# A change to a kernel

A Trainium2 kernel in Tile. Each change is traced through the code before it is run; then its result is given, and at the end why.

## The inputs

From the reference program:

~~~python
D_MODEL = 1024
BATCH = 1
SEQ = 1024
DEPTH = 1
HEAD_DIM = 64
W_FOX = (D_MODEL * 3 // 8) // HEAD_DIM * HEAD_DIM
N_HEADS_FOX = W_FOX // HEAD_DIM
CONV_CH = D_MODEL // 4
W_DIL = D_MODEL - W_FOX - CONV_CH
N_HEADS_DIL = W_DIL // HEAD_DIM
DILATION_PAIRS = ((128, 1), (512, 4), (2048, 16))
CONV_K = 31
FFN_CONV_K = 3
D_FF = ((8 * D_MODEL // 3 + 127) // 128) * 128
Q_BLOCK = 128
EPS = 1e-6
OFF_QA = 0
OFF_KA = OFF_QA + W_FOX
OFF_VA = OFF_KA + W_FOX
OFF_FA = OFF_VA + W_FOX
OFF_QB = OFF_FA + N_HEADS_FOX
OFF_KB = OFF_QB + W_DIL
OFF_VB = OFF_KB + W_DIL
OFF_GV = OFF_VB + W_DIL
OFF_GG = OFF_GV + CONV_CH
N_IN = OFF_GG + CONV_CH
kernel_name = 'hybrid_fox_dilated_conformer_convffn'
_first_inputs = setup_inputs
_narrow_inputs = setup_inputs
~~~

The reference program's inputs, by name, type and shape:

~~~text
x: float32 [1, 1024, 1024]
ln1_g: float32 [1, 1024]
w_in: float32 [1, 1024, 2822]
b_forget: float32 [1, 6]
g_out_fox: float32 [1, 384]
g_out_dil: float32 [1, 384]
conv_w: float32 [1, 31, 256]
conv_b: float32 [1, 256]
cnorm_g: float32 [1, 256]
cnorm_b: float32 [1, 256]
w_o: float32 [1, 1024, 1024]
ln2_g: float32 [1, 1024]
w_up: float32 [1, 1024, 5632]
ffn_conv_w: float32 [1, 3, 5632]
ffn_conv_b: float32 [1, 5632]
w_down: float32 [1, 2816, 1024]
g_final: float32 [1024]
~~~

## The kernel

This version passes the check below. Parts that the changes do not touch are left out, as marked.

~~~python
from itertools import chain
from contextlib import ExitStack, nullcontext
import concourse.bass as bass
import concourse.tile as tile
from concourse import mybir
from concourse._compat import with_exitstack
F32 = mybir.dt.float32
F32R = mybir.dt.float32r
BF16 = mybir.dt.bfloat16
AF = mybir.ActivationFunctionType
ALU = mybir.AluOpType
PSUM = bass.MemoryType.PSUM
P = 128
S = 1024
D = 1024
DT = D // P
NT = S // P
HALF = 512
NFOX = 6
NPAIR = 3
DFF = 2816
NFF = DFF // P
EPS = 1e-6
BIG = 1e30
WS = (2, 2, 0.6, 2, 0.6, 2, 0.6, 2)
WT = (1.4, 1.0, 1.8, 1.4, 1.4, 1.4, 2.2, 0.2)
TOTAL = sum(WS) + sum((n // 2 + 1) * w for n, w in enumerate(WT))
# ... lines 28 to 40 stand in the diff
C_FB = C_FW + 3 * 44
C_BF = C_FB + 44
N_PAR = C_BF + NFOX
@with_exitstack
def hybrid_trunk(ctx: ExitStack, tc: tile.TileContext, xT, par, win, wvf, wo, wup, wdn,
                 tri, ident, dtab, outT):
    nc = tc.nc
    V, A, G, T = nc.vector, nc.scalar, nc.gpsimd, nc.tensor
    cp = ctx.enter_context(tc.tile_pool(name="cp", bufs=1))
    wp = ctx.enter_context(tc.tile_pool(name="wp", bufs=4))
    ap_ = ctx.enter_context(tc.tile_pool(name="ap", bufs=16))
    dram = ctx.enter_context(tc.tile_pool(name="dram", bufs=1, space=bass.MemoryType.DRAM))
    A.preload_act_table_set("natural_log_exp_and_others")
    prm = cp.tile([P, N_PAR], F32, name="prm")
    onf = cp.tile([P, P], F32, name="onf")
    V.memset(onf, 1.0)
    epst = cp.tile([P, 1], F32, name="epst")
    V.memset(epst, EPS)
    def ln_exp_set():
        tc.keep_in_program_order(A.preload_act_table_set("natural_log_exp_and_others"))
    def col(c):
        return prm[:, c:c + 1]
    def act_tile(name, dt=F32R):
        return ap_.tile([P, S], dt, tag="act", name=name, bufs=16)
    def pair_tile(name, shape=None, dt=F32R):
        return ap_.tile(shape or [P, S], dt, tag="pair", name=name, bufs=8)
    def load_w(src, kt, name, hi_eng=None, lo_eng=None):
        with tc.high_priority():
            raw = wp.tile([P, 4, P], F32, tag="raw", name=f"raw_{name}", bufs=2)
            nc.sync.dma_start(raw[:, 0:kt, :], src)
            hi = wp.tile([P, 4, P], F32R, tag="wh", name=f"wh_{name}", bufs=3)
            lo = wp.tile([P, 4, P], F32R, tag="wl", name=f"wl_{name}", bufs=3)
            if hi_eng is G:
                G.tensor_scalar(hi[:, 0:kt], raw[:, 0:kt], 1.0, 0.0, op0=ALU.mult, op1=ALU.add)
            elif hi_eng is V:
                V.tensor_copy(hi[:, 0:kt], raw[:, 0:kt])
            else:
                A.copy(hi[:, 0:kt], raw[:, 0:kt])
            (lo_eng or G).tensor_sub(lo[:, 0:kt], raw[:, 0:kt], hi[:, 0:kt].bitcast(F32))
        return [(hi[:, j, :], lo[:, j, :]) for j in range(kt)]
    def load_chunk(src, kt, name, **kw):
        w = []
        for k0 in range(0, kt, 4):
            n = min(4, kt - k0)
            w += load_w(src[:, k0:k0 + n, :], n, f"{name}_{k0}", **kw)
        return w
    def mm3(ps, w, x, sl, first, last, **kw):
        wh, wl = w
        xh, xl = x
        T.matmul(ps, lhsT=wh, rhs=xh[:, sl], start=first, stop=False, **kw)
        T.matmul(ps, lhsT=wh, rhs=xl[:, sl], start=False, stop=False, **kw)
        T.matmul(ps, lhsT=wl, rhs=xh[:, sl], start=False, stop=last, **kw)
# ... lines 93 to 98 left out
        for _ in gen:
            pass
    def mm_all(ps, ws, xs, sl):
        drain(mm_gen(ps, ws, xs, sl))
    def colsum(ps, *srcs):
        for n, o in enumerate(srcs):
            T.matmul(ps, lhsT=onf, rhs=o, start=n == 0, stop=n == len(srcs) - 1)
    def rsqrt(out, ps, n_mean, v, t):
        A.activation(t, ps, AF.Ln, scale=1.0 / n_mean, bias=epst)
        V.tensor_scalar(v, ps, -0.5 / n_mean, -0.5 * EPS, op0=ALU.mult, op1=ALU.add)
        A.activation(out, t, AF.Exp, scale=-0.5)
        V.tensor_mul(t, out, out)
        V.tensor_mul(t, t, v)
        V.scalar_tensor_tensor(out, t, 1.5, out, op0=ALU.add, op1=ALU.mult)
    HS = [slice(0, HALF), slice(HALF, S)]
    xh_ = [[], []]
    def X(e, i, sl=slice(0, HALF)):
        return xh_[i][e // 2][:, e % 2, sl]
    YORD = (6, 7, 0, 1, 2, 3, 4, 5)
    with ExitStack() as cb_:
        bp = cb_.enter_context(tc.tile_pool(name="bp", bufs=1))
# ... lines 120 to 123 left out
        trf = bp.tile([P, P], F32, tag="tr", name="trf", bufs=1)
# ... lines 125 to 134 left out
            return ps1.tile([P, HALF], F32, tag="sc", name=name, bufs=5)
        def pt_ps(name):
            return ps1.tile([P, HALF], F32, tag="sc", name=name, bufs=5)
# ... lines 138 to 141 left out
        order = (12, 14, 13, 15)
        xs = []
        acc = bp.tile([P, S], F32, tag="cbA", name="xacc", bufs=1)
        wq = [[], []]
        gps = [[mm_ps("gv0a"), mm_ps("gv0b")], [s_ps("gg0a"), s_ps("gg0b")]]
        sq = None
        for k in range(DT):
# ... lines 149 to 167 left out
            else:
                if k % 2 == 1:
                    sq = bp.tile([P, 2, S], F32, tag="VS", name=f"sq{k}", bufs=3)
# ... lines 171 to 174 left out
        r1b = cp.tile([P, S], F32, tag="rb", name="r1b", bufs=1)
# ... lines 176 to 179 left out
        for r in range(2):
            for to in range(2):
                src, dst = slice(64 * r, 64 * r + 64), slice(64 * to, 64 * to + 64)
# ... lines 183 to 222 left out
        for g in range(4):
            raw = sp_tile(f"wvr{g}", [P, 2, 390])
# ... lines 225 to 231 left out
        VS = [bp.tile([P, NT, 4, 64], F32R, tag="VS", name=f"VS{p}", bufs=3) for p in range(NPAIR)]
        gate_mul(0)
        taps = conv_taps(0)
        for t in range(NT):
            ps = (s_ps if t % 2 else mm_ps)(f"vps{t}")
            sl = slice(P * t, P * t + P)
# ... lines 238 to 244 left out
            for p in range(NPAIR):
                src = vf[:, P * p:P * p + P].rearrange("p (h d) -> p h d", d=64)
# ... lines 247 to 251 left out
        def proj_q(pr, out):
# ... lines 253 to 255 left out
            for i in range(2):
                ps = mm_ps(f"qps{pr}_{i}")
                yield from mm_gen(ps, w, xs, HS[i])
                qs = bp.tile([P, HALF], F32, tag="ev", name=f"qs{pr}_{i}", bufs=2)
# ... lines 260 to 278 left out
        def proj_v(pr, out):
# ... lines 280 to 283 left out
            def turn_v(i, vs):
# ... lines 285 to 287 left out
                src = tp.rearrange("p (t h d) -> p t h d", t=4, d=64)
# ... lines 289 to 307 left out
        def attention(pr, a, bias, fox, y, ahead):
            (QH, QL), (KH, KL), VSp = a["Q"], a["K"], a["V"]
            steps = [(i, h) for i in range(NT // 2) for h in range(2)]
            ws, todo = {}, []
            den = [bp.tile([P, 8], F32, tag="den", name=f"den{pr}_{f}", bufs=3) for f in range(2)]
            def scores(qi):
                nk = P * (qi + 1)
                qsl = slice(P * qi, nk)
# ... lines 316 to 351 left out
                row = bp.tile([8, P], F32, tag="tr", name=f"row{pr}_{f}", bufs=1)
                A.copy(row, tp[0:8, 0:P])
                nc.sync.dma_start(rdd[pr][f], row)
            def divide(i):
                r = bp.tile([P, 256], F32, tag="rdb", name=f"rdb{pr}_{i}", bufs=1)
                for h in range(2):
                    n = 4 * h + 2 * (i % 2)
                    src = rdd[pr][i // 2][n:n + 2].rearrange("(o a) s -> o (a s)", o=1)
# ... lines 360 to 376 left out
            def values(i, h, m, av, phl):
                for kk in range(2):
                    kt = 2 * m + kk
                    vt = VSp[:, kt, 2 * h:2 * h + 2, :].rearrange("p f d -> p (f d)")
                    full = m < i or kk == 0
                    o = av[:, 0:256] if full else av[:, P:256]
                    r = slice(256 * kk, 256 * kk + 256 if full else 384)
                    T.matmul(o, lhsT=vt, rhs=phl[0][:, r], start=kt == 0, stop=False)
                    T.matmul(o, lhsT=vt, rhs=phl[1][:, r], start=False, stop=kt == 2 * i + 1)
            def finish(i, h, m, av, phl):
                values(i, h, m, av, phl)
                if m < i:
                    return
                ro = slice(64 * h, 64 * h + 64)
                rx = slice(64 - 64 * h, 128 - 64 * h)
                tmp = bp.tile([P, 256], F32, tag="yt", name=f"yt{pr}_{i}_{h}", bufs=1)
                with tc.high_priority():
                    A.copy(tmp[ro], av[rx])
                    V.tensor_add(y[ro, 256 * i:256 * i + 256], av[ro], tmp[ro])
                if (i % 2, h) == (1, 1):
                    todo.pop()()
                    divide(i)()
                    a.get("half", lambda i: None)(i // 2)
# ... lines 400 to 429 left out
        at = {pr: {} for pr in range(6)}
# ... lines 431 to 434 left out
        ab, z, t2, pl_ = small("lf_a"), small("lf_z"), small("lf_t"), small("lf_p")
        V.tensor_scalar(ab, fgv, -1.0, None, op0=ALU.mult)
        V.tensor_tensor(ab, ab, fgv, op=ALU.min)
        A.activation(z, ab, AF.Exp)
        V.tensor_scalar(t2, z, 2.0, None, op0=ALU.add)
# ... lines 440 to 445 left out
        V.scalar_tensor_tensor(pl_, pl_, 1.0, z, op0=ALU.add, op1=ALU.mult)
        V.tensor_scalar(ab, fgv, 0.0, None, op0=ALU.min)
# ... lines 448 to 466 left out
        def decay(h):
            t = cp.tile([P, S], F32, tag="rb2", name=f"cb{h}", bufs=1) if h % 2 else \
                bp.tile([P, S], F32, tag="cbA", name=f"cb{h}", bufs=1)
            src = st["cd"][:, h, :].rearrange("(o t) s -> o t s", o=1)
            nc.sync.dma_start(t.rearrange("p (t s) -> p t s", s=P), src.broadcast_to([P, NT, P]))
            return t
        def conv_norm(i):
            q, both = [], []
            def add():
                both.append(bp.tile([P, HALF], F32, tag="ev", name=f"cs{i}", bufs=2))
                G.tensor_add(both[0], yc[0][:, HS[i]], yc[1][:, HS[i]])
# ... lines 478 to 483 left out
            def squares():
                for c in range(2):
                    q.append(bp.tile([P, HALF], F32, tag="ph" if c else "pl", name=f"cq{i}{c}", bufs=2))
                    A.activation(q[c], yc[c][:, HS[i]], AF.Square)
                G.tensor_add(q[0], q[0], q[1])
            def scale():
                ps = pt_ps(f"cvar{i}")
                colsum(ps, q[0])
                rb = bp.tile([P, HALF], F32, tag="ev", name=f"crb{i}", bufs=2)
# ... lines 493 to 500 left out
        def group_norm(ys, i, name):
# ... lines 502 to 509 left out
            rb = bp.tile([P, HALF], F32, tag="ev", name=f"{name}r{i}", bufs=2)
# ... lines 511 to 515 left out
        def split(dst, src, g=None, halves=(0, 1)):
# ... lines 517 to 545 left out
        def after(gen, acts):
            for n, _ in enumerate(gen):
                yield
                if n in acts:
                    acts[n]()
# ... lines 551 to 554 left out
        def fill3():
            acc = cp.tile([P, S], F32, tag="rb2", name="rfacc", bufs=1)
# ... lines 557 to 562 left out
            def norm(i):
                ps = pt_ps(f"rfps{i}")
                colsum(ps, acc[:, HS[i]])
                rb = bp.tile([P, HALF], F32, tag="ev", name=f"rf{i}", bufs=2)
# ... lines 567 to 575 left out
        def last_fill():
            for part in range(2):
                for e in range(DT):
                    yield from out(e, 0, part)
                    if part:
                        acc = r2b_[0][:, HS[0]]
# ... lines 582 to 585 left out
                    elif e == 0:
                        r2b_.append(cp.tile([P, S], F32, tag="rb", name="r2b", bufs=1))
        drain(between(proj_q(0, at[0]), taps, 2))
        st["cd"] = decay_sums()
        at[0]["V"] = VS[0]
        drain(between(proj_k(0, at[0]), taps, 2))
        def start(pr):
            fox = pr < 3
            y = cp.tile([P, S], F32, tag="rb2", name="y4", bufs=1) if pr == 4 else y_tile(f"y{pr}")
            (yf if fox else yd).append(y)
            if fox:
                bias = [decay(2 * pr), decay(2 * pr + 1)]
            else:
# ... lines 599 to 601 left out
                bias = [st["tab"]] * 2
            def ahead():
                if pr < 5:
                    drain(fills[pr])
                    mains[pr + 1] = start(pr + 1)
                    for _ in range(AHEAD[1] if pr else 1):
                        yield next(mains[pr + 1])
# ... lines 609 to 634 left out
        ps = pt_ps("r2ps0")
        colsum(ps, r2b[:, HS[0]])
        half_rsqrt(r2b[:, HS[0]], ps, D, "r20")
        for e in range(2, DT):
            drain(out(e, 1, 0))
        y_last = [yhl[k][1] for k in YORD[4:8]]
    fp = ctx.enter_context(tc.tile_pool(name="fp", bufs=1, reuse_waits="tile"))
    ps2 = ctx.enter_context(tc.tile_pool(name="ps2", bufs=8, space=PSUM, reuse_waits="tile"))
    def bank(name):
        return ps2.tile([P, HALF], F32, tag="up", name=name, bufs=8)
    def cb_tile(name, shape=None, dt=F32):
        return fp.tile(shape or [P, 2, HALF], dt, tag="cb", name=name, bufs=12)
    def x_tile(name):
        return fp.tile([P, 2, HALF], F32, tag="x", name=name, bufs=4)
    def ur_tile(name, shape=None):
        return fp.tile(shape or [P, S], F32, tag="ur", name=name, bufs=2)
    ring = []
    START = "RwwwwRw"
    def raw_tile(name, shape=None):
        ring.append(START[len(ring)] if len(ring) < len(START) else ring[-7])
        if ring[-1] == "R":
            return wp.tile(shape or [P, 4, P], F32, tag="raw", name=name, bufs=2)
        return fp.tile(shape or [P, 4, P], F32, tag="rw2", name=name, bufs=5)
    tb = [x_tile(f"tb{k}") for k in range(4)]
    sq2 = ur_tile("sq2", [P, 2, HALF])
    r2vt = cp.tile([P, 2, HALF], F32, tag="rb2", name="r2vt", bufs=1)
    comb = {}
    def half_pair(name, pool, dt=F32):
        if pool == "a":
            return ap_.tile([P, 2, HALF], dt, tag="act", name=name, bufs=16)
        return cb_tile(name, None, dt)
    low = []
    def comb_low():
        if low:
            low.pop()()
    def comb_split(b, k, src):
        t = half_pair(f"{b}_{k}", place[b, k], F32R)
        A.copy(t[:, 0, :], src)
        comb_low()
        def f():
# ... lines 675 to 701 stand in the diff
    def wsplit(j, n, t, nk=4, eng=G, later=None):
        with tc.high_priority():
            wcount[0] += 1
            pool, tag, b = (fp, "x", 1) if wcount[0] % 4 == 0 else (wp, "", 3)
            hi = pool.tile([P, 4, P], F32R, tag=f"{tag}wh", name=f"wh{j}_{n}", bufs=b)[:, 0:nk]
            lo = pool.tile([P, 4, P], F32R, tag=f"{tag}wl", name=f"wl{j}_{n}", bufs=b)[:, 0:nk]
            A.copy(hi, t)
            f = lambda: eng.tensor_sub(lo, t, hi.bitcast(F32))
            if later is None:
                f()
# ... lines 712 to 722 stand in the diff
        pool = max(free, key=lambda p: free[p])
        assert free[pool] > 0
        free[pool] -= 1
        if pool == "a":
# ... lines 727 to 764 stand in the diff
        A.activation(cc, ur, AF.Identity, scale=col(wc + 2), bias=col(C_FB + NFF * v + j))
    def conv_tap(j, ur, cc, v, d):
        wc = C_FW + 3 * (NFF * v + j)
        V.scalar_tensor_tensor(cc[:, d:], ur[:, 0:S - d], col(wc + 2 - d), cc[:, d:],
                               op0=ALU.mult, op1=ALU.add)
    def cg_tile(j):
        return cp.tile([P, S], F32, tag="rb", name=f"cg{j}", bufs=1)
    def cv_tile(j):
# ... lines 773 to 780 stand in the diff
        b11, b12, b21, b22 = b1[:, 0], b1[:, 1], b2[:, 0], b2[:, 1]
        tiles = []
# ... lines 783 to 789 stand in the diff
        def sums():
            ta, tb = tiles
            V.tensor_add(ta[:, 0], ta[:, 1], b11)
# ... lines 793 to 811 stand in the diff
    ur, gated, tail = {}, {}, {}
    def after(j, n, new=None):
        urg, urv = ur[j]
        if n == 0:
            gated[j] = (new or cg_tile)(j), cv_tile(j)
        cg, cv = gated[j]
        if n == 0:
            conv_first(j, urv, cv, 1)
            conv_tap(j, urv, cv, 1, 1)
        elif n == 1:
            conv_first(j, urg, cg, 0)
            conv_tap(j, urv, cv, 1, 2)
        elif n == 2:
            conv_tap(j, urg, cg, 0, 1)
        elif n == 3:
            conv_tap(j, urg, cg, 0, 2)
        elif n == 4:
# ... lines 829 to 835 stand in the diff
            raw[j, b] = raw_tile(f"a{b}_{j}")
            nc.sync.dma_start(raw[j, b], src)
        def wsums(j, n):
            a11, a12, a21, a22 = (raw.get((j, b)) for b in (11, 12, 21, 22))
            if n == 1:
                raw[j, "s1"] = raw_tile(f"s1_{j}")
                V.tensor_add(raw[j, "s1"], a21, a22)
            elif n == 2:
                raw[j, "s2"] = raw_tile(f"s2_{j}")
                V.tensor_sub(raw[j, "s2"], raw[j, "s1"], a11)
            elif n == 3:
                V.tensor_sub(a21, a11, a21)
            else:
                raw[j, "s4"] = raw_tile(f"s4_{j}")
                V.tensor_sub(raw[j, "s4"], a12, raw[j, "s2"])
        SRC = {1: 11, 4: 22, 6: "s2", 7: 21, 5: "s1", 2: 12, 3: "s4"}
        def prep(g):
            j, n = FIRST + g // NP, SORD[g % NP]
            if j < n_last:
                hl[g] = wsplit(j, n, raw[j, SRC[n]], eng=G if (g - FRONT) % NP in (4, 5) else V)
        def evict(j, k):
            if k == 0:
                M[j, "u1"] = cp.tile([P, HALF], F32, tag="rb2", name=f"u1_{j}", bufs=1)
                A.copy(M[j, "u1"], M[j, "A"])
            elif k == 2:
                ur[j] = [None, ur_tile(f"urv{j}")]
                A.copy(ur[j][1][:, HS[0]], M[j, "A"])
            elif k == 3:
                h0 = ur[j][1][:, HS[0]]
                V.tensor_add(h0, M[j, 7], h0)
                V.tensor_sub(h0, h0, M[j, 4])
            elif k == 4:
                h1 = ur[j][1][:, HS[1]]
                A.copy(h1, M[j, "A"])
                V.tensor_add(h1, M[j, 7], h1)
            elif k == 5:
                ur[j][0] = ur_tile(f"urg{j}")
                V.tensor_add(ur[j][0][:, HS[0]], M[j, 2], M[j, "u1"])
            elif k == 6:
                A.copy(ur[j][0][:, HS[1]], M[j, "A"])
# ... lines 876 to 883 left out
        for g in range(FRONT):
# ... lines 885 to 887 left out
        for j in range(FIRST, n_last):
            nxt = j + 1 < n_last
            for k, n in enumerate(SORD):
                g = (j - FIRST) * NP + k
                if k == 0:
                    M[j, "A"] = bank(f"mA_{j}")
                elif n in (4, 7, 2):
                    M[j, n] = bank(f"m{n}_{j}")
                if n in (4, 7, 2):
                    prod(M[j, n], n, hl[g])
                else:
                    prod(M[j, "A"], n, hl[g], first=n == 1, skip_group_check=True)
                if k:
                    evict(j, k - 1)
                elif j > FIRST:
                    evict(j - 1, 6)
                if nxt and k == 0:
# ... lines 905 to 907 left out
                if nxt and k == 3:
                    wsums(j + 1, 1)
                if nxt and k == 4:
                    wsums(j + 1, 2)
                if nxt and k == 5:
                    load(j + 1, 12)
                    wsums(j + 1, 3)
                prep(g + FRONT)
                if k < 4:
                    after(j - 1, k + 1)
                if k >= 4 and tail.get(j - 1):
                    tail[j - 1].pop(0)()
                if k == 6:
# ... lines 921 to 958 stand in the diff
    acc2 = r2b[:, HS[1]]
    g1 = [half_pair(f"g1_{k}", "c") for k in range(4)]
    b11, b21 = [[tb[k][:, r, :] for k in range(4)] for r in range(2)]
    b12, b22 = [[g1[k][:, r, :] for k in range(4)] for r in range(2)]
    def slot_load(s):
        j, i, q = slots[s]
        src = wo[i][:, 4:8] if j == "o" else wup[j + NFF * (q % 2)][:, 4 * (q // 2):4 * (q // 2) + 4]
        raws[s] = raw_tile(f"d{s}")
        nc.sync.dma_start(raws[s], src)
    def slot_prep(s):
        ws_[s] = wsplit("s", s, raws.pop(s), eng=G if s < 11 else V, later=later)
    def slot_mm(s):
        j, i, q = slots[s]
        w = ws_.pop(s)
        if j == "o":
            ps_[s] = bank(f"o{i}")
            prod(ps_[s], 0, w, x=y_last)
        elif i == 0:
            ps_[j, q] = bank(f"p{j}_{q}")
            prod(ps_[j, q], 1 if q < 2 else 2, w, skip_group_check=True)
        else:
            if j == 3 and q < 2:
                ps_[j, q + 4] = bank(f"p{j}_{q + 4}")
            prod(ps_[j, q % 2 + (4 if j == 3 else 0)], 5 if q < 2 else 3, w,
                 first=j == 3 and q < 2, skip_group_check=True)
    def slot_evict(s):
        j, i, q = slots[s]
        gone.add(s)
        if j == "o":
            x = X(i, 1)
            V.tensor_add(x, ps_[s], x)
            A.activation(acc2 if i == 0 else r2vt[:, 1] if i == DT - 1 else sq2[:, i % 2], x, AF.Square)
# ... lines 991 to 993 left out
        if (i, q) == (0, 2):
            ur[j] = [ur_tile(f"ur{j}_{c}") for c in range(2)] if j != 1 else \
                [cp.tile([P, S], F32, tag="rb2", name="ur1g", bufs=1), cb_tile("ur1v", [P, S])]
        u = ur[j][q - 2][:, HS[i]]
        if i == 0 or j == 3:
            A.copy(u, ps_[j, q + 2 * i])
            later.append(lambda: V.tensor_add(u, ps_[j, q - 2], u))
            return 1
        A.copy(u, ps_[j, q - 2])
        return 0
    def scaled(dst, e, i):
        V.scalar_tensor_tensor(dst, X(e, i), col(C_LN2 + e), r2b[:, HS[i]], op0=ALU.mult, op1=ALU.mult)
    def jobs_():
        for r, b in enumerate((b11, b21)):
            for k in range(4):
                def f(r=r, b=b, k=k):
                    scaled(b[k], 4 * r + k, 0)
                    comb_split(("b11", "b21")[r], k, b[k])
# ... lines 1012 to 1019 left out
            def f(k=k):
                scaled(b12[k], k, 1)
                V.tensor_sub(b12[k], b12[k], b11[k])
                comb_split("t1", k, b12[k])
            yield 0, 3, f
        for k in range(4):
            def f(k=k):
                scaled(b22[k], 4 + k, 1)
                comb_split("b22", k, b22[k])
# ... lines 1029 to 1046 left out
        def conv_gate(j):
            cg = gated[j][0] = x_tile(f"cg{j}").rearrange("p i s -> p (i s)")
# ... lines 1049 to 1055 left out
        def conv_end(j):
            comb_low()
            cg, cv = gated[j]
# ... lines 1059 to 1078 left out
        for first, gens in ((0, [combos(0)]), (0, [combos(1)]), (21, [conv_value(0), combos(2)]),
# ... lines 1080 to 1083 left out
            while True:
                got = []
                def f(gen=gen, got=got):
                    got.append(next(gen, None))
                    return got[0]
                yield first, None, f
                if got[0] is None:
                    break
    def pro_steps():
        for n in range(5):
            next(pro)
            yield 1
    def spread():
        todo = jobs_()
        job = next(todo)
        for s in range(FRONT):
            slot_load(s)
        for s in range(FRONT):
            slot_prep(s)
            slot_load(s + FRONT)
        while later:
            later.pop(0)()
        units = 0
        def work(units):
            nonlocal job
            while units > 0 and job and job[0] <= s:
                u = job[2]()
                units -= (job[1] if job[1] is not None else u) or 0
                job = next(todo, None)
            return units
        for s in range(len(slots)):
# ... lines 1115 to 1118 left out
            if 3 <= s < 2 + DT - 1:
                V.tensor_add(acc2, acc2, sq2[:, (s - 2) % 2])
                units -= 1
            n = s + FRONT
            if n < len(slots):
                slot_prep(n)
                units -= n >= 11
                if n + FRONT < len(slots):
                    slot_load(n + FRONT)
            else:
                units = work(99)
                assert job is None
                next(pro)
            units = work(units)
            while later:
                later.pop(0)()
        assert job is None
        slot_evict(len(slots) - 1)
# ... lines 1137 to 1248 stand in the diff
    import concourse.bacc as bacc
    from concourse.bass_utils import run_bass_kernel_spmd
    def arr(a):
        return np.asarray(a, dtype=np.float32)
    def cols(v):
        return arr(v).reshape(-1, P).T
    def chunks(w):
        k, n = w.shape
        return np.ascontiguousarray(w.reshape(k // P, P, n // P, P).transpose(2, 1, 0, 3))
    wi = arr(w_in)[0]
    blocks = [wi[:, 0:384], wi[:, 384:768], wi[:, 1158:1542], wi[:, 1542:1926],
              wi[:, 2310:2566], wi[:, 2566:2822], wi[:, 1926:2310]]
    win = chunks(np.concatenate(blocks, axis=1))
    wvf = np.ascontiguousarray(wi[:, 768:1158].reshape(4, 2, P, 390).transpose(0, 2, 1, 3))
# ... lines 1263 to 1269 stand in the diff
        cols(conv_b), cols(cnorm_g), cols(cnorm_b),
        arr(conv_w)[0].T.reshape(2, P, 31).transpose(1, 0, 2).reshape(P, 62),
        arr(ffn_conv_w)[0].T.reshape(44, P, 3).transpose(1, 0, 2).reshape(P, 132),
        cols(ffn_conv_b),
        np.broadcast_to(arr(b_forget)[0], (P, NFOX)),
    ], axis=1)
    xT = np.ascontiguousarray(arr(x)[0].T.reshape(DT, P, S))
    idx = np.arange(P)
    tri = (idx[:, None] <= idx[None, :]).astype(np.float32)
    delta = (S - P) + idx[:, None] - np.arange(S)[None, :]
    mult = ((delta >= 0) & (delta <= 128)).astype(np.int64) \
        + ((delta >= 0) & (delta <= 512) & (delta % 4 == 0)) \
        + ((delta >= 0) & (delta <= 2048) & (delta % 16 == 0))
    dtab = np.where(mult > 0, -np.log(np.maximum(mult, 1)), BIG).astype(np.float32)
    ins = dict(xT=xT, par=np.ascontiguousarray(par), win=win, wvf=wvf, wo=wo, wup=wup, wdn=wdn,
               tri=tri, ident=np.eye(P, dtype=np.float32), dtab=dtab)
    nc = bacc.Bacc("TRN2", target_bir_lowering=False, num_devices=1)
    aps = {k: nc.dram_tensor(f"in_{k}", v.shape, F32, kind="ExternalInput").ap() for k, v in ins.items()}
    aps["outT"] = nc.dram_tensor("outT", (DT, P, S), F32, kind="ExternalOutput").ap()
# ... lines 1289 to 1291 left out
    return np.ascontiguousarray(r.results[0]["outT"].reshape(D, S).T).reshape(1, S, D)
~~~

## The check

Each version is built for the chip and then run in the instruction-level simulator with its race detector on. The run must end, and the outputs must be finite and agree with the reference within bounds. A version can fail by a data race, a semaphore race, a deadlock, NaN or inf, wrong values, a read of memory that it has not written, or a refusal by the build. The simulator fills memory that was never written with NaN and refuses most reads of bytes that still belong to an earlier tile. Tile gives a tile its slot at its first write; tiles of one tag take their slots in the order in which the code first writes them, while other ready work may be reordered; a deadlock over slots is found when the kernel is built.

## Change 1, to the kernel above

~~~diff
--- before.py
+++ after.py
@@ -28,13 +28,9 @@
 AHEAD = (3, 1, 1), 2
 F1 = (9, 12, 14, 18, 21, 23, 27, 30)
 F3 = (2, 4, 6, 14, 1, 6, 10)
-FE = (0, 6, 6, 5)
-ORD = (1, 6, 7, 5, 4, 2, 3)
-UORD = (1, 6, 5, 3, 2, 7, 4)
-PARTS = ((0, 1, 2), (3, 4, 5), (6, 7, 8))
+DORD = (1, 7, 6, 4, 2, 5, 3)
+PARTS = ((0, 1, 2, 3), (4, 5, 6, 7), (8, 9, 10))
 NPR = sum(len(g) for g in PARTS)
-LAST = 2 * NPR
-NL = NFF - LAST
 C_LN1, C_LN2, C_GF, C_GFOX, C_GDIL = 0, 8, 16, 24, 27
 C_CB, C_CNG, C_CNB, C_CW = 30, 32, 34, 36
 C_FW = C_CW + 62
@@ -675,27 +671,6 @@
             V.tensor_sub(t[:, 1, :], src, t[:, 0, :].bitcast(F32))
             comb[b, k] = t
         low.append(f)
-    def wsum(j, src=None, n=4):
-        if src is None:
-            src = {11: wup[j][:, 0:4], 12: wup[j][:, 4:8],
-                   21: wup[NFF + j][:, 0:4], 22: wup[NFF + j][:, 4:8]}
-        def tile_(name):
-            return raw_tile(f"{name}_{j}")[:, 0:n]
-        def block(b):
-            t = tile_(f"a{b}")
-            nc.sync.dma_start(t, src[b])
-            return t
-        with tc.high_priority():
-            a11, a21, a22 = block(11), block(21), block(22)
-            s1 = tile_("s1")
-            V.tensor_add(s1, a21, a22)
-            s2 = tile_("s2")
-            V.tensor_sub(s2, s1, a11)
-            V.tensor_sub(a21, a11, a21)
-            a12 = block(12)
-            s4 = tile_("s4")
-            V.tensor_sub(s4, a12, s2)
-        return {1: a11, 2: a12, 3: s4, 4: a22, 5: s1, 6: s2, 7: a21}
     PROD = {1: "b11", 2: "b21", 3: "b22", 4: "t4", 5: "t1", 6: "t2", 7: "t3"}
     FULL = slice(0, HALF)
     wcount = [0]
@@ -712,11 +687,11 @@
             else:
                 later.append(f)
         return [(hi[:, k, :], lo[:, k, :]) for k in range(nk)]
-    def prod(ps, n, w, x=None, first=True, **kw):
+    def prod(ps, n, w, x=None, first=True, sl=FULL, **kw):
         x = x or [comb[PROD[n], k] for k in range(4)]
         x = [(t[:, 0, :], t[:, 1, :]) for t in x]
         for k in range(len(w)):
-            mm3(ps, w[k], x[k], FULL, first and k == 0, k == len(w) - 1, **kw)
+            mm3(ps, w[k], x[k], sl, first and k == 0, k == len(w) - 1, **kw)
     free = {"a": 0, "c": 0}
     place = {(b, k): "c" if b in ("t2", "t3", "t4") else "a" for b in PROD.values() for k in range(4)}
     def slot_tile(name, shape, dt=F32):
@@ -727,38 +702,6 @@
             return ap_.tile(shape, dt, tag="act", name=name, bufs=16), pool
         return cb_tile(name, shape, dt), pool
     td = [dram.tile([P, 7, HALF], F32, tag=f"td{p}", name=f"td{p}") for p in range(NPR)]
-    hd = [dram.tile([P, S], F32, tag=f"hd{p}", name=f"hd{p}") for p in range(NL)]
-    def up(j, then):
-        ws = wsum(j)
-        urg, urv = ur_tile(f"urg{j}"), ur_tile(f"urv{j}")
-        sc = cp.tile([P, 2, HALF], F32, tag="rb2", name=f"sc{j}", bufs=1)
-        u1, u2 = sc[:, 0, :], sc[:, 1, :]
-        h0, h1, g0, g1 = urv[:, HS[0]], urv[:, HS[1]], urg[:, HS[0]], urg[:, HS[1]]
-        M = {}
-        rules = [
-            (1, (), lambda: A.copy(u1, M[1])),
-            (2, (0,), lambda: V.tensor_add(g0, M[2], u1)),
-            (6, (0,), lambda: V.tensor_add(u2, M[6], u1)),
-            (5, (2,), lambda: V.tensor_add(h1, M[5], u2)),
-            (3, (3,), lambda: V.tensor_add(g1, M[3], h1)),
-            (7, (2,), lambda: V.tensor_add(h0, M[7], u2)),
-            (5, (4, 5), lambda: V.tensor_add(h1, M[5], h0)),
-            (4, (6,), lambda: V.tensor_sub(h0, h0, M[4])),
-        ]
-        done = set()
-        def evict():
-            for n, (m, need, f) in enumerate(rules):
-                if n not in done and m in M and done.issuperset(need):
-                    f()
-                    done.add(n)
-        for n in UORD:
-            w = wsplit(j, n, ws[n])
-            M[n] = bank(f"m{n}_{j}")
-            prod(M[n], n, w)
-            evict()
-            then(n)
-        assert len(done) == len(rules)
-        return urg, urv
     cvs = {}
     def conv_first(j, ur, cc, v):
         wc = C_FW + 3 * (NFF * v + j)
@@ -773,8 +716,6 @@
         cvs[j] = x_tile(f"cv{j}")
         return cvs[j].rearrange("p i s -> p (i s)")
     def store(j):
-        if j >= LAST:
-            return [lambda: nc.sync.dma_start(hd[j - LAST], cvs[j].rearrange("p i s -> p (i s)"))]
         if j % 2 == 0:
             return []
         p, b1, b2 = j // 2, cvs.pop(j - 1), cvs.pop(j)
@@ -783,7 +724,7 @@
         def diffs():
             nc.sync.dma_start(td[p][:, 0, :], b11)
             nc.sync.dma_start(td[p][:, 5:7, :], b2)
-            tiles.extend((x_tile(f"ta{p}"), x_tile(f"tb{p}")))
+            tiles.extend(ur_tile(f"t{n}{p}", [P, 2, HALF]) if j == NFF - 1 else x_tile(f"t{n}{p}") for n in "ab")
             ta, tb = tiles
             V.tensor_sub(ta[:, 1], b22, b12)
             V.tensor_sub(tb[:, 0], b12, b11)
@@ -793,19 +734,9 @@
             nc.sync.dma_start(td[p][:, 1:3, :], ta)
         def rest():
             ta, tb = tiles
-            G.tensor_sub(tb[:, 1], ta[:, 0], b21)
+            G.tensor_sub(tb[:, 1], b21, ta[:, 0])
             nc.sync.dma_start(td[p][:, 3:5, :], tb)
         return [diffs, sums, rest]
-    def gate(j, urg, urv):
-        cg, cv = cg_tile(j), cv_tile(j)
-        for ur, cc, v in ((urg, cg, 0), (urv, cv, 1)):
-            conv_first(j, ur, cc, v)
-            for d in (1, 2):
-                conv_tap(j, ur, cc, v, d)
-        A.activation(cg, cg, AF.Silu)
-        V.tensor_mul(cv, cv, cg)
-        for f in store(j):
-            f()
     SORD = (1, 4, 6, 7, 5, 2, 3)
     FIRST, FRONT = 4, 3
     NP = len(SORD)
@@ -829,7 +760,7 @@
             A.activation(cg, cg, AF.Silu)
             V.tensor_mul(cv, cv, cg)
             tail[j] = store(j)
-    def pipeline(n_last):
+    def pipeline(n_last, hook):
         hl, M, raw = {}, {}, {}
         def load(j, b):
             src = {11: wup[j][:, 0:4], 12: wup[j][:, 4:8], 21: wup[NFF + j][:, 0:4], 22: wup[NFF + j][:, 4:8]}[b]
@@ -921,38 +852,100 @@
                     after(j, 0)
                     if nxt:
                         wsums(j + 1, 4)
-        evict(n_last - 1, 6)
-        for n in range(1, 5):
-            after(n_last - 1, n)
-        for f in tail[n_last - 1]:
-            f()
-    hc = {}
-    jobs = [(g, n, p) for g in range(len(PARTS)) for n in ORD for p in PARTS[g]]
-    loaded = {}
-    def feed():
-        while jobs and sum(free.values()):
-            g, n, p = jobs.pop(0)
-            i = ORD.index(n)
-            c = (i + 1) // 2
-            if (p, c) not in loaded:
-                t = loaded[p, c] = x_tile(f"tr{p}_{c}")
-                if c:
-                    nc.sync.dma_start(t, td[p][:, 2 * c - 1:2 * c + 1, :])
-                else:
-                    nc.sync.dma_start(t[:, 0], td[p][:, 0, :])
-            src = loaded[p, c][:, (i + 1) % 2 if c else 0]
-            t, pool = slot_tile(f"hc{p}_{n}", [P, 2, HALF], F32R)
-            hc[p, n] = t, pool
-            A.copy(t[:, 0, :], src)
-            (V if (i + p) % 3 else G).tensor_sub(t[:, 1, :], src, t[:, 0, :].bitcast(F32))
-    def release(n):
-        for k in range(4):
-            free[place[PROD[n], k]] += 1
-        feed()
+                if not nxt:
+                    hook(k)
+        ending.append(lambda: (evict(n_last - 1, 6), after(n_last - 1, 1)))
+        for n in (2, 3, 4):
+            ending.append(lambda n=n: after(n_last - 1, n))
+        for k in range(3):
+            ending.append(lambda: tail[n_last - 1].pop(0)())
+    TD = {1: 0, 6: 1, 7: 2, 5: 3, 4: 4, 2: 5, 3: 6}
+    WD = {1: (11,), 7: (21,), 6: (21, 22), 4: (22,), 2: (12,), 5: (11,), 3: (12,)}
+    NC = len(PARTS)
+    DS = [(1, m, c) for c in range(NC) for m in range(4)] + \
+        [(n, m, c) for n in DORD[1:] for m in range(4) for c in range(NC)]
+    PH = 4 * NC
+    hc, trs, raw_d, wd, keep, keeps = {}, {}, {}, {}, {}, []
+    ending, low_d, places = [], [], []
+    def tr_load(n, q):
+        k = len(trs) % 2 if len(trs) < 9 else (2, 3, 1, 0)[(len(trs) - 9) % 4]
+        if k == len(places):
+            places.append(x_tile(f"tr{k}"))
+        t = trs[n, q] = places[k]
+        for r in range(2):
+            p = 2 * q + r
+            if p < NPR and (n, p) != (1, NPR - 1):
+                nc.sync.dma_start(t[:, r], td[p][:, TD[n], :])
+    def hc_make(n, p, eng):
+        src = cvs[2 * p][:, 0] if (n, p) == (1, NPR - 1) else trs[n, p // 2][:, p % 2]
+        t, pool = slot_tile(f"hc{p}_{n}", [P, 2, HALF], F32R)
+        hc[p, n] = t, pool
+        A.copy(t[:, 0, :], src)
+        low_d.append(lambda: eng.tensor_sub(t[:, 1, :], src, t[:, 0, :].bitcast(F32)))
+    def d_load(s):
+        if s >= len(DS):
+            return
+        n, m, c = DS[s]
+        k0, nk = PARTS[c][0], len(PARTS[c])
+        def block(t, b):
+            r, k = b // 10 - 1, k0 + NPR * (b % 10 - 1)
+            nc.sync.dma_start(t, wdn[m + 4 * r][:, k:k + nk])
+            return t
+        if n == 1:
+            if s % 2 == 0:
+                keeps.append(slot_tile(f"keep{s}", [P, 2, 4, P])[0])
+            keep[m, c] = block(keeps[-1][:, s % 2, 0:nk], 11)
+            raw_d[s] = [keep[m, c]]
+        else:
+            raw_d[s] = [block(raw_tile(f"e{b}_{s}")[:, 0:nk], b) for b in WD[n]]
+    def d_sum(s):
+        if s >= len(DS):
+            return
+        n, m, c = DS[s]
+        r, k = raw_d[s], keep[m, c]
+        if n == 7:
+            V.tensor_sub(r[0], k, r[0])
+        elif n == 6:
+            V.tensor_add(r[0], r[0], r[1])
+            V.tensor_sub(k, r[0], k)
+            raw_d[s] = [k]
+        elif n == 5:
+            V.tensor_add(r[0], r[0], k)
+        elif n == 3:
+            V.tensor_sub(r[0], r[0], k)
+    def d_split(s):
+        if s < len(DS):
+            n, m, c = DS[s]
+            wd[s] = wsplit(f"d{s}", n, raw_d.pop(s)[0], len(PARTS[c]), V, low_d)
+    def d_low():
+        while low_d:
+            low_d.pop(0)()
+    def ahead(s):
+        d_load(s + FRONT + 3)
+        d_sum(s + FRONT + 1)
+        d_split(s + FRONT)
+    def last_up(k):
+        for q in range(4):
+            free[place[PROD[SORD[k]], q]] += 1
+        if k == 0:
+            tr_load(1, 0)
+            tr_load(1, 1)
+        else:
+            hc_make(1, k - 1, G if k % 3 else V)
+        if k == 5:
+            hc_make(1, NPR - 1, G)
+        s = k - NP
+        if s + FRONT + 3 >= 0:
+            d_load(s + FRONT + 3)
+        if s + FRONT >= 0:
+            d_split(s + FRONT)
+        d_low()
+        if k in (2, 4, 6):
+            tr_load(1, k // 2 + 1)
     HT = ((0, 0), (1, 0), (0, 1), (1, 1), (2, 0), (2, 1), (3, 0), (3, 1))
     slots = [("o", e, 0) for e in range(DT)] + [(j, i, q) for j, i in HT for q in range(4)]
     slots[18:22] = slots[20:22] + slots[18:20]
-    pro = pipeline(NFF - 1)
+    pro = pipeline(NFF, last_up)
     LATE = [slots.index(s) for s in ((3, 0, 2), (3, 0, 3))]
     later = []
     raws, ws_, ps_, gone = {}, {}, {}, set()
@@ -1137,112 +1130,126 @@
         later.pop(0)()
         after(FIRST - 1, 0)
         drain(pro)
+    def down():
+        bank_a = [bank(f"da{m}") for m in range(4)]
+        bank_b = [bank(f"db{m}") for m in range(4)]
+        def result(s):
+            n, m, c = DS[s]
+            if c < NC - 1:
+                return
+            ps = bank_a[m] if n in (1, 6, 5, 3) else bank_b[m]
+            x = X(m + (4 if n in (7, 6, 4, 5) else 0), 1 if n in (7, 5, 3) else 0)
+            V.tensor_add(x, ps, x)
+        extra = {}
+        def at(s, f):
+            extra.setdefault(s, []).append(f)
+        for s, f in enumerate(ending):
+            at(s, f)
+        at(4, ln_exp_set)
+        fin = {}
+        def square(i, e, first=False):
+            if first:
+                fin["acc", i] = ur_tile("facc0", [P, 2, HALF]) if i == 0 else \
+                    cp.tile([P, 2, HALF], F32, tag="rb2", name="facc1", bufs=1)
+            if "sq" not in fin:
+                fin["sq"] = cp.tile([P, 2, HALF], F32, tag="rb", name="fsq", bufs=1)
+            acc = fin["acc", i][:, 0]
+            sq = acc if first else fin["sq"][:, e % 2]
+            A.activation(sq, X(e, i), AF.Square)
+            if not first:
+                low_d.append(lambda: V.tensor_add(acc, acc, sq))
+        def norm0(k):
+            acc, rf = fin["acc", 0][:, 0], fin["acc", 0][:, 1]
+            if k == 0:
+                fin["t"] = ur_tile("ft", [P, 2, HALF])
+                colsum(bank_b[0], acc)
+            v, t = fin["t"][:, 0], fin["t"][:, 1]
+            if k == 1:
+                A.activation(t, bank_b[0], AF.Ln, scale=1.0 / D, bias=epst)
+                low_d.append(lambda: V.tensor_scalar(v, bank_b[0], -0.5 / D, -0.5 * EPS, op0=ALU.mult, op1=ALU.add))
+            elif k == 2:
+                A.activation(rf, t, AF.Exp, scale=-0.5)
+                low_d.append(lambda: V.tensor_mul(t, rf, rf))
+            elif k == 3:
+                V.tensor_mul(t, t, v)
+                V.scalar_tensor_tensor(rf, t, 1.5, rf, op0=ALU.add, op1=ALU.mult)
+        def send(e, i, sl=FULL):
+            c = HALF * i
+            nc.sync.dma_start(outT[e:e + 2, :, c + sl.start:c + sl.stop].rearrange("e p s -> p e s"),
+                              xh_[i][e // 2][:, :, sl])
+        def scale0(e):
+            V.scalar_tensor_tensor(X(e, 0), X(e, 0), col(C_GF + e), fin["acc", 0][:, 1],
+                                   op0=ALU.mult, op1=ALU.mult)
+            if e % 2:
+                send(e - 1, 0)
+        s2, s5, s3 = (PH * DORD.index(n) for n in (2, 5, 3))
+        for m in range(4):
+            at(s2 + 1 + m, lambda m=m: square(0, m + 4, m == 0))
+            at(s2 + NC * (m + 1) + 1, lambda m=m: square(0, m))
+            at(s3 + m, lambda m=m: square(1, m + 4, m == 0))
+            if m < 3:
+                at(s3 + NC * (m + 1) + 1, lambda m=m: square(1, m))
+        for k in range(4):
+            at(s5 + 3 + k, lambda k=k: norm0(k))
+        for e in range(DT):
+            at(s5 + 7 + e, lambda e=e: scale0(e))
+        hcs = {0: [(1, 6)], 1: [(1, 7)], 2: [(1, 8), (1, 9)]}
+        tr_at = {}
+        for i, n in enumerate(DORD[1:]):
+            for p in range(NPR):
+                s = PH * i + p + 3
+                hcs[s] = [(n, p)]
+                if p % 2 == 0:
+                    tr_at.setdefault(s - (2 if i == 0 else 5), []).append((n, p // 2))
+        end = len(DS) - NC
+        for s in range(end):
+            n, m, c = DS[s]
+            ps = bank_a[m] if n in (1, 6, 5, 3) else bank_b[m]
+            prod(ps, n, wd.pop(s), x=[hc[p, n][0] for p in PARTS[c]],
+                 first=c == 0 and n in (1, 7, 2), skip_group_check=True)
+            if m == 3:
+                for p in PARTS[c]:
+                    free[hc[p, n][1]] += 1
+            if s:
+                result(s - 1)
+            for f in extra.pop(s, ()):
+                f()
+            ahead(s)
+            for hn, p in hcs.get(s, ()):
+                hc_make(hn, p, G if (p % 2 if hn == 4 else p % 3 == 2) else V)
+            d_low()
+            for x in tr_at.get(s, ()):
+                tr_load(*x)
+        result(end - 1)
+        square(1, 2)
+        d_low()
+        for e in (4, 5, 6):
+            A.activation(X(e, 1), X(e, 1), AF.Identity, scale=col(C_GF + e))
+        acc, rf = fin["acc", 1][:, 0], fin["acc", 1][:, 1]
+        v, t = fin["t"][:, 0], fin["t"][:, 1]
+        sq = fin["sq"][:, 1]
+        qs = (slice(0, 256), slice(256, HALF))
+        ps, pf = bank_a[3], bank_b[1]
+        for q in qs:
+            for c in range(NC):
+                prod(ps[:, q], 3, wd[end + c], x=[hc[p, 3][0] for p in PARTS[c]], first=False, sl=q,
+                     skip_group_check=True)
+        for q in qs:
+            V.tensor_add(X(3, 1, q), ps[:, q], X(3, 1, q))
+            A.activation(sq[:, q], X(3, 1, q), AF.Square)
+            colsum(pf[:, q], acc[:, q], sq[:, q])
+            rsqrt(rf[:, q], pf[:, q], D, v[:, q], t[:, q])
+            for e in (4, 5, 7, 6, 0, 1, 2, 3):
+                if e in (4, 5, 6):
+                    G.tensor_mul(X(e, 1, q), X(e, 1, q), rf[:, q])
+                else:
+                    V.scalar_tensor_tensor(X(e, 1, q), X(e, 1, q), col(C_GF + e), rf[:, q],
+                                           op0=ALU.mult, op1=ALU.mult)
+            for e in (4, 0, 6, 2):
+                send(e, 1, q)
     with tc.manual_schedule(engines={nc.vector.engine, nc.scalar.engine, nc.gpsimd.engine}):
         spread()
-    ur_last = up(NFF - 1, release)
-    us_ = [cp.tile([P, 2, HALF], F32, tag="rb2", name="u2_0", bufs=1)]
-    for g, prs in enumerate(PARTS):
-        nk = len(prs)
-        k0 = 2 * prs[0]
-        for m in range(4):
-            ka, kb = slice(k0, k0 + nk), slice(k0 + nk, k0 + 2 * nk)
-            ws = wsum(f"d{g}_{m}", {11: wdn[m][:, ka], 12: wdn[m][:, kb],
-                                    21: wdn[m + 4][:, ka], 22: wdn[m + 4][:, kb]}, nk)
-            if (g, m) == (0, 1):
-                gate(NFF - 1, *ur_last)
-                ln_exp_set()
-                us_.append(ur_tile("u2_1", [P, 2, HALF]))
-            u2 = us_[m // 2][:, m % 2, :]
-            c11, c12, c21, c22 = [X(m + 4 * r, i) for r in range(2) for i in range(2)]
-            for n in ORD:
-                w = wsplit(f"d{g}_{m}", n, ws[n], nk)
-                ps = bank(f"d{n}_{g}_{m}")
-                prod(ps, n, w, x=[hc[p, n][0] for p in prs])
-                with tc.high_priority():
-                    if n == 1 and g == 0:
-                        A.copy(u2, ps)
-                    for c in {1: (c11, u2), 2: (c11,), 3: (c12,), 4: (), 5: (c12, c22), 6: (u2,), 7: (c21, c22)}[n]:
-                        if (n, g) != (1, 0) or c is not u2:
-                            V.tensor_add(c, ps, c)
-                    if n == 4:
-                        V.tensor_sub(c21, c21, ps)
-                if m == 3:
-                    for p in prs:
-                        free[hc[p, n][1]] += 1
-                    feed()
-            if g == len(PARTS) - 1:
-                for c in (c12, c21, c22):
-                    G.tensor_add(c, c, u2)
-    hlast = []
-    for j in range(NL):
-        raw = x_tile(f"hr{j}").rearrange("p i s -> p (i s)")
-        nc.sync.dma_start(raw, hd[j])
-        hh, hl = (slot_tile(f"h{n}{j}", [P, S], F32R)[0] for n in "hl")
-        hlast.append((hh, hl))
-        for h in HS:
-            A.copy(hh[:, h], raw[:, h])
-            V.tensor_sub(hl[:, h], raw[:, h], hh[:, h].bitcast(F32))
-    wl_ = []
-    for e in range(DT):
-        wt = slot_tile(f"wl{e}", [P, 2, 4, P], F32R)[0]
-        raw = raw_tile(f"rl{e}")[:, 0:NL]
-        nc.sync.dma_start(raw, wdn[e][:, LAST:NFF, :])
-        A.copy(wt[:, 0, 0:NL], raw)
-        V.tensor_sub(wt[:, 1, 0:NL], raw, wt[:, 0, 0:NL].bitcast(F32))
-        wl_.append([(wt[:, 0, k, :], wt[:, 1, k, :]) for k in range(NL)])
-    QW, QN = 256, S // 256
-    def half_of(q):
-        c = QW * q % HALF
-        return QW * q // HALF, slice(c, c + QW)
-    def finish(q, fa, sq):
-        qsl = slice(QW * q, QW * q + QW)
-        hsl = half_of(q)
-        ps = bank(f"fps{q}")
-        colsum(ps[:, 0:QW], fa[:, 0, :], *sq)
-        rf_ = fa[:, 1, :]
-        rsqrt(rf_, ps[:, 0:QW], D, fa[:, 2, :], fa[:, 3, :])
-        for g in range(2):
-            o = slot_tile(f"fo{q}_{g}", [P, 4, QW])[0]
-            for e4 in range(4):
-                x_ = X(4 * g + e4, *hsl)
-                if e4 < 3 - (g and q == QN - 1):
-                    V.scalar_tensor_tensor(o[:, e4, :], x_, col(C_GF + 4 * g + e4), rf_,
-                                           op0=ALU.mult, op1=ALU.mult)
-                else:
-                    G.tensor_mul(o[:, e4, :], x_, rf_)
-            nc.sync.dma_start(outT[4 * g:4 * g + 4, :, qsl].rearrange("e p s -> p e s"), o)
-    todo = None
-    free.update(a=12, c=8)
-    for q in range(QN):
-        qsl = slice(QW * q, QW * q + QW)
-        fa = slot_tile(f"fa{q}", [P, 4, QW])[0]
-        fs = slot_tile(f"fs{q}", [P, 4, QW])[0]
-        facc = fa[:, 0, :]
-        dl = []
-        for e in range(DT):
-            dl.append(bank(f"dl{q}_{e}"))
-            if q == 0:
-                for k in range(NL - 1):
-                    mm3(dl[e][:, 0:QW], wl_[e][k], hlast[k], qsl, k == 0, False)
-        for e in range(DT):
-            ps = dl[e][:, 0:QW]
-            for k in range(NL - 1 if q == 0 else 0, NL):
-                mm3(ps, wl_[e][k], hlast[k], qsl, k == 0, k == NL - 1)
-            x_ = X(e, *half_of(q))
-            with tc.high_priority() if q == QN - 1 else nullcontext():
-                V.tensor_add(x_, ps, x_)
-                sq = facc
-                if e > 0:
-                    sq = fs[:, e % 4, :]
-                A.activation(sq, x_, AF.Square)
-                if 0 < e < (DT - 1 if q == QN - 1 else DT):
-                    (V if q == QN - 1 and e > 5 else G).tensor_add(facc, facc, sq)
-            if e % 4 == 3 or (q, e) == (QN - 1, DT - 2):
-                A.activation(x_, x_, AF.Identity, scale=col(C_GF + e))
-            if e == FE[q] and todo is not None:
-                finish(*todo)
-        todo = (q, fa, [sq] if q == QN - 1 else [])
-    finish(*todo)
+        down()
 def kernel(x, ln1_g, w_in, b_forget, g_out_fox, g_out_dil, conv_w, conv_b, cnorm_g, cnorm_b,
            w_o, ln2_g, w_up, ffn_conv_w, ffn_conv_b, w_down, g_final):
     import numpy as np
@@ -1263,7 +1270,7 @@
     wo = np.ascontiguousarray(chunks(arr(w_o)[0])[:, :, [6, 7, 0, 1, 2, 3, 4, 5], :])
     wup = chunks(arr(w_up)[0])
     wdn = chunks(arr(w_down)[0])
-    order = [2 * p + r for g in PARTS for r in range(2) for p in g] + list(range(LAST, NFF))
+    order = [2 * p + r for r in range(2) for p in range(NPR)]
     wdn = np.ascontiguousarray(wdn[:, :, order, :])
     par = np.concatenate([
         cols(ln1_g), cols(ln2_g), cols(g_final), cols(g_out_fox), cols(g_out_dil),
~~~

### Trace

1. Hunks in order.
 - Constants: `DORD` replaces `ORD`/`UORD`, `PARTS` becomes 4+4+3, NPR = 11; `LAST`, `NL`, `FE` go.
 - `wsum`, `up`, `gate`, `feed`, `release`, `hd` go; `prod` gains `sl`.
 - `store`: pair 10 uses tag "ur" for ta/tb; the sign of `tb[:, 1]` flips.
 - `pipeline(NFF, last_up)`: a hook in the last j, its closing work moved into `ending`.
 - New `tr_load`, `hc_make`, `d_load`, `d_sum`, `d_split`, `last_up`, `down`: tags x, act, cb, raw/rw2, wh/wl, ur, rb, rb2, up.
 - `down()` runs inside `manual_schedule`.
 - Host: `order` regrouped for `wdn`.

2. Algebra. With B blocks b11 (even j, half 0), b12, b21 (odd j), b22: `ta[:,1]` = b22−b12 = T3, `tb[:,0]` = b12−b11 = T1, `ta[:,0]` = T3+b11 = T2, and now `tb[:,1]` = b21−T2 = −T4. td planes are 0 b11, 1 T2, 2 T3, 3 T1, 4 −T4, 5 b21, 6 b22; `TD` agrees. Does the flipped sign survive? bank_a takes n = 1, 6, 5, 3: P1, then U2 = P1+P6, U2+P5, U2+P5+P3. bank_b takes 7, then 4 (P7−P4), then a fresh start for 2. `result` adds: C11 += P1 and P2; C22 += P7 and U2+P5; C21 += U2 and P7−P4; C12 += U2+P5+P3. These are the four Winograd sums, so the sign is right.

3. Weights. 7: `r[0]` = A11−A21. 6: A21+A22, then `k` = S1−A11 = S2 stored back into keep. 5: a11+S2 = S1. 3: a12−S2 = S4. keep is overwritten in d_sum for s = 24..35 (steps 20..31), after the n = 7 sums (steps 8..19) and the n = 1 splits. `k0 + NPR*(b%10-1)` picks even or odd rows under the new host order, ending at 10+11 = 21. Indices agree.

4. PSUM. Eight "up" slots: bank_a's four first writes (s = 0..3) take the slots of j = 20, all evicted. bank_b is first written from s = 12; j = 21's "A" is read by `evict(n_last - 1, 6)` at s = 0. `first` is true at c = 0 of n = 1, 7, 2. The other groups accumulate where bits are set; the Trainium skill (PSUM) says VectorE and ScalarE do not change those bits. Does `result(s-1)` run too late, after the next product has begun? At s = 48, prod starts bank_b[0] while result(47) reads bank_b[3]; different banks. bank_b[0] serves norm0 at s = 63, after n = 2's last result at s = 60.

5. The last product, s = 81..83, is taken outside the loop. `end` = 84−3 = 81; ahead(80) splits 83, so wd[81..83] exist. `ps[:, q]` and `x[:, sl]` are both 256 wide, first=False onto bits set by earlier full-bank writes. In `pf`, the q = 1 colsum starts while q = 0 has been consumed; its first_mm clears bits, not data, and bank-level dependencies order the readers.

6. hi/lo ring. Three wp slots plus one fp slot make a cycle of four; split s+3 reuses that of s−1, whose product has been issued. `low_d` is flushed at the end of every step, long before prod(s). last_up's d_split(0..2) fall at k = 4, 5, 6, where `prep` makes nothing more.

7. act/cb counts. last_up frees 4 per k, 28 in all. By k = 6, seven hc and three keeps are taken, leaving 18. Is an assert reachable? k = 1: after a = 4, c = 4, hc and keep0 take one each. In steady state, before the first releases of a phase (its step 9), live are 11 + 6 hc + 6 keeps = 23 of 28. The n = 1 phase releases at s = 3, 7, 11, with no more live. All shapes are 4 KiB per partition. The assert holds.

8. Timing of hc. Made at 12i+p+3 for phase i+1: p = 3 at 6, p = 7 at 10, p = 10 at 13; first used at 12, 13 and 14. For n = 1, p = 6, 7 come at s = 0, 1 (used at 4) and 8, 9 at s = 2 (used at 8). (1,10) reads `cvs[20]` at k = 5; after(20,4) finished it at k = 3 and store(21) pops it only at s = 3.

9. tr buffers. Loads 0..8 alternate places 0 and 1: (1,4) overwrites place 0 at k = 6 after hc 5; (7,0) takes place 1 at s = 1 after hc (1,7); (7,1) takes place 0 at s = 3 after (1,9) at s = 2. Then (7,4)→2 at s = 9, (6,0)→3 at 10, (7,5)→1 at 11, (6,1)→0 at 12, (6,2)→2 at 14 after p = 9 at 12, (6,3)→3 at 16 after (6,0)'s hc, p = 1, in that same step. Middle: (4,0)→2 at 22 after p = 5 at 20. Each overwrite follows the last read in program order. (7,5) loads only r = 0 and only p = 10 is read.

10. x slots: tr0, tr1, cv20, cv21 fill four. tr2 and tr3 at s = 9, 10 need cv20 and cv21 released; `sums` at s = 5 is the last reader of cv20 and `rest` at s = 6 of cv21, and ta10/tb10 sit in "ur". No cycle.

11. raw ring of 7. n = 6 takes two per slot: at load of t+6, t+5 and t+4 hold four, t+3 is already summed into keep; six live. Each reuse waits on work earlier in program order.

12. Norm. square(0, ·) falls at 49..52 and 52, 55, 58, 61, after the matching results; norm0 begins at 63; scale0 at 67..74. For half 1, the extra at s = 82 is never reached, but `square(1, 2)` after the loop replaces it; e = 3 enters through `sq[:, q]`. e = 4, 5, 6 are scaled by gain on ScalarE, then by rf on GpSimd; the rest in one instruction. GpSimd touches only SBUF. `rf`, `v`, `t` are written before use.

13. Names: no printed line still uses `LAST`, `NL`, `FE`, `feed` or `hd`. `ln_exp_set` at s = 4 follows the final Silu at s = 3; the inner workings of `keep_in_program_order` under the manual schedule are not printed.

14. Forecast: no fault found. The riskiest new access is the reuse of x slots by tr2/tr3 beside pair 10, closed by `ur_tile(f"t{n}{p}", ...) if j == NFF - 1` and by `rest` at s = 6. A pass is expected, with residual risk in the builder's handling of the larger manual region.

Verdict before the run: it passes the check (chance of passing: 85 in 100).

### Result

The version passed the check.

## Why change 1 passed

A near version deadlocked:

~~~text
DeadlockException: Deadlock detected!
Tile e21_19_9977 (needed by I-9978, InstDMACopy from kernel.py::893) is waiting for a slot of tag 'raw' of pool 'wp' (bufs=2); all of that tag's slots are held by e21_12_9822, e21_14_9863.
Tile e21_20_9996 (needed by I-9997, InstDMACopy from kernel.py::893) is waiting for a slot of tag 'rw2' of pool 'fp' (bufs=5); all of that tag's slots are held by e21_13_9843, e21_15_9886, e21_16_9906, e21_17_9929, e21_18_9952.
Tile tb10_9767 (needed by I-9769, InstTensorTensor from kernel.py::730) is waiting for a slot of tag 'x' of pool 'fp' (bufs=4); all of that tag's slots are held by cv20_9450, cv21_9638, ta10_9766, tr7_1_9675.
[cut]
~~~

From that version to this one (the hunks that bear on the fault; 2 others are left out):

~~~diff
--- before.py
+++ after.py
@@ -725,5 +725,5 @@
             nc.sync.dma_start(td[p][:, 0, :], b11)
             nc.sync.dma_start(td[p][:, 5:7, :], b2)
-            tiles.extend((x_tile(f"ta{p}"), x_tile(f"tb{p}")))
+            tiles.extend(ur_tile(f"t{n}{p}", [P, 2, HALF]) if j == NFF - 1 else x_tile(f"t{n}{p}") for n in "ab")
             ta, tb = tiles
             V.tensor_sub(ta[:, 1], b22, b12)
@@ -867,11 +867,10 @@
     PH = 4 * NC
     hc, trs, raw_d, wd, keep, keeps = {}, {}, {}, {}, {}, []
-    ending, low_d = [], []
+    ending, low_d, places = [], [], []
     def tr_load(n, q):
-        pool = "u" if (n, q) in ((7, 2), (7, 3), (7, 5)) else "b" if (n, q) == (7, 4) else "x"
-        name = f"tr{n}_{q}"
-        t = ur_tile(name, [P, 2, HALF]) if pool == "u" else x_tile(name) if pool == "x" else \
-            cp.tile([P, 2, HALF], F32, tag="rb", name=name, bufs=1)
-        trs[n, q] = t
+        k = len(trs) % 2 if len(trs) < 9 else (2, 3, 1, 0)[(len(trs) - 9) % 4]
+        if k == len(places):
+            places.append(x_tile(f"tr{k}"))
+        t = trs[n, q] = places[k]
         for r in range(2):
             p = 2 * q + r
@@ -1195,11 +1194,12 @@
         for e in range(DT):
             at(s5 + 7 + e, lambda e=e: scale0(e))
-        hcs = {}
+        hcs = {0: [(1, 6)], 1: [(1, 7)], 2: [(1, 8), (1, 9)]}
+        tr_at = {}
         for i, n in enumerate(DORD[1:]):
             for p in range(NPR):
-                s = PH * i + p + (i == 0)
-                hcs[s] = n, p
-                if p % 2 == 0 and (n, p) != (7, 0):
-                    at(s - 3, lambda n=n, p=p: tr_load(n, p // 2))
+                s = PH * i + p + 3
+                hcs[s] = [(n, p)]
+                if p % 2 == 0:
+                    tr_at.setdefault(s - (2 if i == 0 else 5), []).append((n, p // 2))
         end = len(DS) - NC
         for s in range(end):
@@ -1216,8 +1216,9 @@
                 f()
             ahead(s)
-            if s in hcs:
-                hn, p = hcs[s]
+            for hn, p in hcs.get(s, ()):
                 hc_make(hn, p, G if (p % 2 if hn == 4 else p % 3 == 2) else V)
             d_low()
+            for x in tr_at.get(s, ()):
+                tr_load(*x)
         result(end - 1)
         square(1, 2)
~~~

The tightest place is tag `x`, four slots. In the last up pass `tr0`, `tr1`, `cv20` and `cv21` fill it. Since `places` keeps and rewrites its tiles, `tr0` and `tr1` are not given back for pair 10. The line that keeps this safe is `tiles.extend(ur_tile(f"t{n}{p}", [P, 2, HALF]) if j == NFF - 1 else x_tile(f"t{n}{p}") for n in "ab")`. It puts `ta10` and `tb10` in tag `ur`, free after `after(21, 3)` at s = 2, before `diffs` at s = 4. `tr2` and `tr3` come only at s = 9 and 10, after `sums` at s = 5 and `rest` at s = 6 have last read the cv tiles.

The near version took `x` for both. Its message shows `tb10` waiting while `cv20`, `cv21`, `ta10` and `tr7_1` hold the four slots. There `at(s - 3, ...)` loaded (7,1) at s = 0, and its second reader, `hc_make` of (7,3), came at s = 4 after `diffs`. Its subtraction is on `V`, likely queued behind the `tb10` subtraction that needs the slot. The waiting `e21_19` and `e21_20` are likely consequences. The message shows only the wait and the holders; that a slot is reused only after its holder's last access is Tile's release rule.

On a chip. No chip run of this version is shown, and a pass in the simulator leaves that open.

The trace in hindsight. The forecast was right. Step 10 decided it: `tr0`, `tr1`, `cv20` and `cv21` fill `x`, pair 10 goes to `ur`, and `sums` at s = 5 and `rest` at s = 6 free the cv slots before s = 9. Step 9's place order recounts correctly, including (7,4) to 2 at 9, (6,0) to 3 at 10 and (7,5) to 1 at 11. Step 7's count of 23 live out of 28 also holds. Step 11's six live is right inside n = 6 but misses the peak on entering it: at s = 20 `d_load(26)` comes before `d_split(23)`, so slots 23 to 26 hold 1 + 2 + 2 + 2 = seven of seven raw slots. Its conclusion stands, since each reuse still waits only on work earlier in program order. Step 13 left `keep_in_program_order` under the manual schedule open, resting on unprinted workings; the result settles that the build accepts it here. Step 14 named the riskiest access correctly.

To carry over. When a rewrite adds tiles to a small tag in a manually ordered region, list the holders at each first write and, if they fill the tag, check that the last access of at least one of them is issued before that write, on the same engine too.
